# Attention value windows rebuilt as full-partition buffers, with added same-engine ordering semaphores and a semaphore increment after register-valued waits

A Trainium2 kernel in raw Bass, reviewed for correctness before it was run.

## The reference

~~~python
import jax, jax.numpy as jnp
from jax import lax
import numpy as np
D_MODEL = 1024
BATCH = 1
SEQ = 2048
DEPTH = 1
CHUNK = 64
D_MIX = D_MODEL
HEAD_DIM = 64
ATTN_WIDTH = D_MIX // 2
N_HEADS = ATTN_WIDTH // HEAD_DIM
N_KV_HEADS = 2
KV_GROUP = N_HEADS // N_KV_HEADS
WINDOW = 128
WINDOW_CHUNKS = WINDOW // CHUNK
POOL_WIDTH = D_MIX - ATTN_WIDTH
POOL_WINDOWS = (2, 4, 8, 16)
N_POOL_GROUPS = len(POOL_WINDOWS)
POOL_GROUP = POOL_WIDTH // N_POOL_GROUPS
D_FF = 2816
CONV_WIDTH = 3
NORM_EPS = 1e-6
NEG_INF = -1e30
Q_COLS = N_HEADS * HEAD_DIM
KV_COLS = N_KV_HEADS * HEAD_DIM
IN_WIDTH = Q_COLS + 2 * KV_COLS + POOL_WIDTH
kernel_name = "hybrid_swa_sink_pool_convglu"
def rms_norm(x, g):
    xf = x.astype(jnp.float32)
    y = xf * lax.rsqrt(jnp.mean(xf * xf, axis=-1, keepdims=True) + NORM_EPS)
    return y * g.astype(jnp.float32)
def shift_chunks(t, j):
    if j == 0:
        return t
    return jnp.concatenate([jnp.zeros_like(t[:, :j]), t[:, :-j]], axis=1)
def band(t):
    return jnp.concatenate([shift_chunks(t, j) for j in reversed(range(WINDOW_CHUNKS))], axis=2)
def sliding_window_sink_attention(q, k, v, sinks):
    B, S = q.shape[0], q.shape[1]
    nc = S // CHUNK
    q = q.reshape(B, nc, CHUNK, N_KV_HEADS, KV_GROUP, HEAD_DIM)
    kb = band(k.reshape(B, nc, CHUNK, N_KV_HEADS, HEAD_DIM))
    vb = band(v.astype(jnp.float32).reshape(B, nc, CHUNK, N_KV_HEADS, HEAD_DIM))
    scores = jnp.einsum('bnqkgd,bnskd->bnkgqs', q, kb) * (HEAD_DIM ** -0.5)
    chunk_idx = jnp.arange(nc)[:, None]
    key_offset = (WINDOW_CHUNKS - 1) - jnp.arange(WINDOW_CHUNKS * CHUNK)[None, :] // CHUNK
    valid = (chunk_idx - key_offset) >= 0
    scores = jnp.where(valid[None, :, None, None, None, :], scores, NEG_INF)
    sink = jnp.broadcast_to(sinks.astype(jnp.float32).reshape(1, 1, N_KV_HEADS, KV_GROUP, 1, 1),
                            scores.shape[:-1] + (1,))
    probs = jax.nn.softmax(jnp.concatenate([scores, sink], axis=-1), axis=-1)[..., :-1]
    out = jnp.einsum('bnkgqs,bnskd->bnqkgd', probs, vb)
    return out.reshape(B, S, Q_COLS)
def multiscale_pool(p, pool_w, pool_b, pool_scale):
    B, S = p.shape[0], p.shape[1]
    pf = p.astype(jnp.float32).reshape(B, S, N_POOL_GROUPS, POOL_GROUP)
    pos = jnp.arange(S)
    outs = []
    for g, w in enumerate(POOL_WINDOWS):
        xg = pf[:, :, g]
        cs = jnp.cumsum(xg, axis=1)
        cs_lag = jnp.pad(cs, ((0, 0), (w, 0), (0, 0)))[:, :S]
        count = jnp.minimum(pos + 1, w).astype(jnp.float32)[None, :, None]
        mixed = (cs - cs_lag) / count - xg
        outs.append(jnp.einsum('bsc,cd->bsd', mixed, pool_w[g].astype(jnp.float32))
                    + pool_b[g].astype(jnp.float32))
    return jnp.concatenate(outs, axis=-1) * pool_scale.astype(jnp.float32)
def conv_glu(h, w_up, conv_w, conv_b, w_down):
    S = h.shape[1]
    u = h @ w_up.astype(jnp.float32)
    u_pad = jnp.pad(u, ((0, 0), (CONV_WIDTH - 1, 0), (0, 0)))
    cw = conv_w.astype(jnp.float32)
    c = sum(u_pad[:, j:j + S] * cw[j] for j in range(CONV_WIDTH)) + conv_b.astype(jnp.float32)
    gate, val = jnp.split(c, 2, axis=-1)
    return (jax.nn.silu(gate) * val) @ w_down.astype(jnp.float32)
def setup_inputs(seed: int = 0) -> dict:
    key = jax.random.key(seed)
    ks = jax.random.split(key, 16)
    f32 = jnp.float32
    L = DEPTH
    nrm = lambda k, shape, s: jax.random.normal(k, shape, f32) * s
    return {
        "x": jax.random.normal(ks[0], (BATCH, SEQ, D_MODEL), f32),
        "norm1_g": 1.0 + nrm(ks[1], (L, D_MODEL), 0.05),
        "w_in": nrm(ks[2], (L, D_MODEL, IN_WIDTH), D_MODEL ** -0.5),
        "q_norm_g": 1.0 + nrm(ks[3], (L, HEAD_DIM), 0.05),
        "k_norm_g": 1.0 + nrm(ks[4], (L, HEAD_DIM), 0.05),
        "attn_sinks": nrm(ks[5], (L, N_HEADS), 0.5),
        "pool_w": nrm(ks[6], (L, N_POOL_GROUPS, POOL_GROUP, POOL_GROUP), POOL_GROUP ** -0.5),
        "pool_b": nrm(ks[7], (L, N_POOL_GROUPS, POOL_GROUP), 0.02),
        "pool_scale": 1.0 + nrm(ks[8], (L, POOL_WIDTH), 0.1),
        "w_out": nrm(ks[9], (L, D_MIX, D_MODEL), D_MIX ** -0.5),
        "norm2_g": 1.0 + nrm(ks[10], (L, D_MODEL), 0.05),
        "w_up": nrm(ks[11], (L, D_MODEL, 2 * D_FF), D_MODEL ** -0.5),
        "conv_w": nrm(ks[12], (L, CONV_WIDTH, 2 * D_FF), CONV_WIDTH ** -0.5),
        "conv_b": nrm(ks[13], (L, 2 * D_FF), 0.02),
        "w_down": nrm(ks[14], (L, D_FF, D_MODEL), D_FF ** -0.5),
    }
def reference(x, norm1_g, w_in, q_norm_g, k_norm_g, attn_sinks, pool_w, pool_b, pool_scale,
              w_out, norm2_g, w_up, conv_w, conv_b, w_down):
    B, S, _ = x.shape
    h_res = x.astype(jnp.float32)
    for l in range(DEPTH):
        h = rms_norm(h_res, norm1_g[l])
        proj = h @ w_in[l].astype(jnp.float32)
        q = proj[..., :Q_COLS].reshape(B, S, N_HEADS, HEAD_DIM)
        k = proj[..., Q_COLS:Q_COLS + KV_COLS].reshape(B, S, N_KV_HEADS, HEAD_DIM)
        v = proj[..., Q_COLS + KV_COLS:Q_COLS + 2 * KV_COLS].reshape(B, S, N_KV_HEADS, HEAD_DIM)
        p = proj[..., Q_COLS + 2 * KV_COLS:]
        q = rms_norm(q, q_norm_g[l])
        k = rms_norm(k, k_norm_g[l])
        a = sliding_window_sink_attention(q, k, v, attn_sinks[l])
        m = multiscale_pool(p, pool_w[l], pool_b[l], pool_scale[l])
        h_res = h_res + jnp.concatenate([a, m], axis=-1) @ w_out[l].astype(jnp.float32)
        h2 = rms_norm(h_res, norm2_g[l])
        h_res = h_res + conv_glu(h2, w_up[l], conv_w[l], conv_b[l], w_down[l])
    return h_res.astype(x.dtype)
_drawn_inputs = setup_inputs
def setup_inputs(seed=0):
    import zlib
    import numpy as np
    out = dict(_drawn_inputs(seed))
    spreads = {}
    factors = {'q_norm_g': 8.0, 'k_norm_g': 8.0, 'attn_sinks': 8.0, 'pool_b': 4.184, 'conv_b': 4.412}
    for name, (base, spread) in spreads.items():
        noise = np.random.default_rng([zlib.crc32(name.encode()), seed]).standard_normal(out[name].shape)
        drawn = base * np.exp(spread * noise) if base else spread * noise
        out[name] = __import__('jax').numpy.asarray(drawn.astype(out[name].dtype))
    for name, factor in factors.items():
        out[name] = (out[name] * factor).astype(out[name].dtype)
    return out
~~~

## The kernel before

This version failed with a data race:

~~~text
RaceCondition: Serialization hazard (Pool instruction with Q7 core 4 reading SBUF partitions 64-79 then Pool instruction with Q7 core 0 reading SBUF partitions 64-79): the earlier instruction is Pool instruction #49 and engine Pool is only synchronized with Pool instructions through #48 when the current instruction issues; two Q7 cores both reading, or both writing, the same 16 SBUF partitions at the same time can corrupt data and hang the Pool engine (seen on trn2 hardware). Make the Pool engine wait for the earlier instruction's completion before it issues the current one.
Earlier instruction:
I-8285 :  PL TensorTensor wait:S[rstd_step]>=4 out=[dt.float32@rstd_set+3:[[4, 128], [1, 1]]] in=[dt.float32@rstd_set+3:[[4, 128], [1, 1]], dt.float32@half_neg_set:[[8, 128], [1, 1]]] op=AluOpType.pow  update:S[rstd_done]++1
Current instruction:
I-8286 :  PL TensorCopy out=[dt.float32@vn_set+40960:[[640, 64], [1, 128]]] in=[dt.float32@vn_set+41472:[[640, 64], [1, 128]]]  update:S[v_kept]++1
~~~

Parts that the change does not touch are left out, as marked.

~~~python
from contextlib import ExitStack
import concourse.bass as bass
from concourse import mybir
ALU = mybir.AluOpType
ACT = mybir.ActivationFunctionType
AX = mybir.AxisListType
F32 = mybir.dt.float32
F32R = mybir.dt.float32r
P = 128
T = 512
NT = T // P
D = 1024
KT = D // P
SEQ = 2048
NB = SEQ // T
HD = 64
QC = 512
KVC = 128
FF = 2816
FT = FF // P
WINDOWS = (2, 4, 8, 16)
CARRY = 16
EPS = 1e-6
NEG = -1e30
UNIT = 1024
RAW = 2
RING = 4
GROUPS = (8, 6, 4, 4)
BASE = (0, 8, 14, 18)
ITERATION = [
# ... lines 31 to 44 left out
PROLOGUE = [s for s in ITERATION if s[0] == "A"]
EPILOGUE = [s for s in ITERATION if s[0] == "F"]
N_PRO = sum(s[3] for s in PROLOGUE)
N_ITER = sum(s[3] for s in ITERATION)
N_ALL = N_PRO + (NB - 1) * N_ITER + sum(s[3] for s in EPILOGUE)
assert N_ITER % RING == 0 and N_ITER % RAW == 0
UP_BANK = {0: 0, 8: 4, 14: 0}
DOWN_BANK = {(0, 0): 4, (0, 1): 0, (1, 0): 0, (1, 1): 4, (2, 0): 0, (2, 1): 0, (3, 0): 0, (3, 1): 4}
TURN_BANK = (4, 0)
POOL_BANK, Q_BANK, KV_BANK, HEAD_BANK = 4, 0, 4, 4
SCORE_BANK = (4, 6, 0, 2)
OUT_BANK = (4, 0)
PER = dict(
    x_loaded=16, sq_done=8, rstd_step=8, rstd_done=8, xs_ready=8, turned=16, hT_hi_done=16, hT_lo_done=16,
    p_copied=4, win_step=18, mix_ready=4, pool_done=4, m_copied=4, mT_step=4, mT_ready=4,
    q_done=3, q_squared=4, q_summed=4, q_step=4, q_rstd=4, q_scaled=4,
    kv_done=3, k_squared=4, k_summed=4, k_step=4, k_rstd=4, k_scaled=4, v_kept=1,
    kT_done=1, kT_copied=1, kT_step=1, kT_ready=1, qT_done=4, qT_hi_done=4, qT_lo_done=4,
    score_done=4, sm_step=12, shift_ready=4, exp_done=4, inv_ready=4, p_scaled=4,
    spread_done=4, PT_hi_done=4, PT_lo_done=4, v_step=4, v_ready=4, mix_done=4, aT_hi_done=4, aT_lo_done=4,
    out_done=6, out_added=8, res_copied=1,
    u_copied=FT, halo_in=FT, halo_kept=FT, conv_step=2 * FT, conv_done=FT, tanh_done=FT, silu_step=3 * FT,
    g_ready=FT, down_done=24, y_added=32, stored=16,
)
START = dict(u_copied=2, g_ready=2)
def at(name, block, k):
    return block * PER[name] + (k + START.get(name, 0))
def bass_hybrid_block(nc, x, norm1_g, w_in, q_norm_g, k_norm_g, attn_sinks, pool_w, pool_b, pool_scale,
# ... lines 73 to 79 left out
    with ExitStack() as ctx:
        def sb(name, shape, dt=F32):
            return ctx.enter_context(nc.sbuf_tensor(name, shape, dt))
        def sem(name):
            return ctx.enter_context(nc.semaphore(name))
# ... lines 85 to 90 left out
        hT_hi = sb("hT_hi", [P, KT, T], F32R)
        hT_lo = sb("hT_lo", [P, KT, T], F32R)
        g_hi = sb("g_hi", [P, 8, T], F32R)
        g_lo = sb("g_lo", [P, 8, T], F32R)
        PT_hi = sb("PT_hi", [P, 2, 4, P], F32R)
        PT_lo = sb("PT_lo", [P, 2, 4, P], F32R)
        kT_hi = sb("kT_hi", [P, NT, 2, 2, HD], F32R)
        kT_lo = sb("kT_lo", [P, NT, 2, 2, HD], F32R)
        k_keep = sb("k_keep", [P, HD])
        vn = sb("vn", [P, NT + 1, KVC])
        V_hi = sb("V_hi", [P, 2, 5, HD], F32R)
        V_lo = sb("V_lo", [P, 2, 5, HD], F32R)
        mix_hi = sb("mix_hi", [P, T], F32R)
        mix_lo = sb("mix_lo", [P, T], F32R)
        pw_hi = sb("pw_hi", [P, 4, P], F32R)
        pw_lo = sb("pw_lo", [P, 4, P], F32R)
        work = sb("work", [P, 4160])
        ub = work[:, 0:2056].rearrange("p (r s t) -> p r s t", r=2, s=2)
        cb = work[:, 2056:4104].rearrange("p (r s t) -> p r s t", r=2, s=2)
# ... lines 110 to 139 left out
        sink_exp = sb("sink_exp", [P, NT, 8])
        row_sum = sb("row_sum", [P, NT, 8])
        den = sb("den", [P, NT, 8])
        inv = sb("inv", [P, NT, 8])
        ps = ctx.enter_context(nc.psum_tensor("ps", [P, 8, 512], F32))
        S = {name: sem(name) for name in PER}
        raw_in = [sem(f"raw_in{i}") for i in range(RAW)]
        split_hi, split_lo, unit_used = sem("split_hi"), sem("split_lo"), sem("unit_used")
        const_in, const_pool, const_cleared = sem("const_in"), sem("const_pool"), sem("const_cleared")
        const_turned, const_step, const_ready = sem("const_turned"), sem("const_step"), sem("const_ready")
        vec_rows = res[:, 0, 0:256].rearrange("p (a n) -> p a n", a=2)
        pw_in = res[:, 1, 0:512].rearrange("p (g n) -> p g n", g=4)
        def as_f32(ap):
            return ap.bitcast(F32)
        def walk(engine, stages):
            def run(order, block_f, block_a, n, u):
                for side, name, args, units in order:
                    stages[name](block_a if side == "A" else block_f, n, u, *args)
                    n, u = n + units, u + units
# ... lines 159 to 169 left out
        CONST_IN = 14 * 16
        CONST_POOL = 9
        CONST_STEP, CONST_READY = 6, 4
        block = ctx.enter_context(nc.Block())
        @block.sync
        def _(sp):
            def load(n, u, k, src):
                r = (u + k) % RAW
                if not isinstance(n, int) or n + k >= RAW:
                    sp.wait_ge(split_lo, n + (k - RAW + 1))
                sp.dma_start(raw[:, r, :].rearrange("p (k n) -> p k n", k=src.shape[1]), src).then_inc(raw_in[r], 16)
            def load_x(a):
                if not first_block(a):
                    sp.wait_ge(S["xs_ready"], at("xs_ready", a - 1, 8))
                    sp.wait_ge(S["res_copied"], at("res_copied", a - 1, 1))
                sp.dma_start(x_a[:], x_v[:, bass.ds(a * NT, NT), :]).then_inc(S["x_loaded"], 16)
            def up(b, n, u, f0, count):
                with sp.Fori(0, count // 2) as j:
                    for i in range(4):
                        col = j * (2 * P) + ((f0 + i // 2) * P + (i % 2) * FF)
                        load(j * 4 + n, u, i, w_up_v[:, :, bass.ds(col, P)])
                if f0 == 0 and not last_block(b):
                    load_x(b + 1)
            def down(b, n, u, g, h):
                for k in range(GROUPS[g] // 2):
# ... lines 195 to 211 left out
            for row, a, src in [(0, 0, conv_w[0, 0]), (44, 0, conv_w[0, 1]), (88, 0, norm1_g[0]),
                                (96, 0, norm2_g[0]), (104, 0, pool_b[0].rearrange("a b -> (a b)")),
                                (108, 0, pool_scale[0]), (0, 1, conv_w[0, 2]), (44, 1, conv_b[0])]:
                v = src.rearrange("(f p) -> f p", p=P)
                sp.dma_start(vec_rows[row:row + v.shape[0], a, :], v).then_inc(const_in, 16)
            sp.dma_start(pw_in, pool_w[0].rearrange("g c d -> c g d")).then_inc(const_in, 16)
            for i in range(2):
                half = slice(i * HD, (i + 1) * HD)
                sp.dma_start(gq[half, :], q_norm_g.rearrange("o d -> d o")).then_inc(const_in, 16)
                sp.dma_start(gk_in[half, :], k_norm_g.rearrange("o d -> d o")).then_inc(const_in, 16)
            sp.dma_start(sink_row[:], attn_sinks[0:1, :].broadcast_to([P, 8])).then_inc(const_in, 16)
            walk(sp, stages_of(up=up, down=down, pool_in=pool_in, q_in=q_in, kv_in=kv_in, out=out_proj))
        @block.tensor
        def _(pe):
            def passes(out_ap, l_hi, l_lo, r_hi, r_lo, first, last):
                pe.matmul(out_ap, l_hi, r_hi, start=first, stop=False)
                pe.matmul(out_ap, l_hi, r_lo, start=False, stop=False)
                return pe.matmul(out_ap, l_lo, r_hi, start=False, stop=last)
            def by_token(n, u, units, per_unit, bank, width, left, signal, before=None):
                total = units * per_unit
                for k in range(units):
# ... lines 233 to 250 left out
            def tokens(t):
                return slice(t * P, (t + 1) * P)
            def up(b, n, u, f0, count):
                if f0 == 0:
                    pe.wait_ge(S["hT_lo_done"], at("hT_lo_done", b, 16))
                elif f0 == 8:
                    pe.wait_ge(S["y_added"], at("y_added", b, 4))
                else:
                    pe.wait_ge(S["y_added"], at("y_added", b, 12))
                with pe.Fori(0, count // 2) as j:
                    for i in range(2):
                        bank = UP_BANK[f0] + 2 * i
                        pe.wait_ge(S["u_copied"], at("u_copied", b, j * 2 + (f0 + i - 1)))
                        for s in range(2):
                            pe.wait_ge(split_lo, n + (j * 4 + (2 * i + s + 1)))
                            w = (u + 2 * i + s) % RING
                            for k in range(KT):
                                c = slice(k * P, (k + 1) * P)
                                mm = passes(ps[:, bank + s, :], w_hi[:, w, c], w_lo[:, w, c],
                                            hT_hi[:, k, :], hT_lo[:, k, :], k == 0, k == KT - 1)
                            mm.then_inc(unit_used, 1)
            def down(b, n, u, g, h):
                last = last_block(b)
                if (g, h) == (0, 1):
                    pe.wait_ge(S["u_copied"], at("u_copied", b, 8))
                elif (g, h) == (1, 0):
                    pe.wait_ge(S["y_added"], at("y_added", b, 8))
                elif (g, h) == (1, 1):
                    pe.wait_ge(S["u_copied"], at("u_copied", b, 14))
                elif (g, h) == (2, 0):
                    pe.wait_ge(S["u_copied"], at("u_copied", b, 22))
                elif (g, h) == (2, 1) and not last:
                    pe.wait_ge(S["q_scaled"], at("q_scaled", b + 1, 4))
# ... lines 284 to 287 left out
                elif (g, h) == (3, 1) and not last:
                    pe.wait_ge(S["out_added"], at("out_added", b + 1, 4))
                elif (g, h) == (3, 1):
                    pe.wait_ge(S["y_added"], at("y_added", b, 16))
                slot0 = {0: 0, 1: 0, 2: 0, 3: 4}[g]
                by_token(n, u, GROUPS[g] // 2, 2, DOWN_BANK[g, h], 512,
                         lambda i, t: (g_hi[:, slot0 + i, tokens(t)], g_lo[:, slot0 + i, tokens(t)]),
                         "down_done",
                         lambda k: pe.wait_ge(S["g_ready"], at("g_ready", b, BASE[g] + 2 * k + 2)))
            def turn(a, n, u, i):
                pe.wait_ge(S["xs_ready"], at("xs_ready", a, 4 * i + 4))
                if i == 1:
                    pe.wait_ge(S["out_added"], at("out_added", a, 8))
                elif not first_block(a):
                    pe.wait_ge(S["y_added"], at("y_added", a - 1, 16))
# ... lines 303 to 321 left out
            def q_in(a, n, u):
# ... lines 323 to 326 left out
                def pool_map(g):
                    pe.wait_ge(S["mix_ready"], at("mix_ready", a, g + 1))
                    pe.wait_ge(S["p_copied"], at("p_copied", a, g + 1))
                    passes(ps[:, POOL_BANK + g, :], pw_hi[:, g, :], pw_lo[:, g, :], mix_hi[:], mix_lo[:],
                           True, True).then_inc(S["pool_done"], 1)
                by_token(n, u, 4, 2, Q_BANK, QC, h_left, "q_done",
                         lambda k: pool_map(k - 2) if k >= 2 else None)
                pool_map(2)
                pool_map(3)
            def kv_in(a, n, u):
                pe.wait_ge(S["m_copied"], at("m_copied", a, 4))
                by_token(n, u, 2, 4, KV_BANK, 2 * KVC, h_left, "kv_done")
            def heads(a, n, u):
                pe.wait_ge(S["k_scaled"], at("k_scaled", a, 4))
                for t in range(NT):
                    mm = pe.transpose(ps[:, HEAD_BANK, tokens(t)], xs[:, t, QC:QC + KVC], ident[:])
                mm.then_inc(S["kT_done"], 1)
                pe.wait_ge(S["q_scaled"], at("q_scaled", a, 4))
                for t in range(NT):
                    if t == 3:
                        pe.wait_ge(S["kT_copied"], at("kT_copied", a, 1))
                    bank = HEAD_BANK + (1 + t) % 4
                    for j in range(4):
# ... lines 350 to 374 left out
            def mix(a, n, u, t):
                pe.wait_ge(S["PT_lo_done"], at("PT_lo_done", a, t + 1))
                pe.wait_ge(S["v_ready"], at("v_ready", a, t + 1))
                for v in range(2):
                    for c in range(2):
                        o = ps[:, SCORE_BANK[t], v * 256:(v + 1) * 256] \
                            .rearrange("p (j c q) -> p c j q", j=2, c=2)[:, c]
                        for i in range(2):
                            z = slice(2 * v + 1 - i, 2 * v + 3 - i)
                            q = slice(i * HD, (i + 1) * HD)
                            mm = passes(o, V_hi[:, c, z].rearrange("p a d -> p (a d)"),
                                        V_lo[:, c, z].rearrange("p a d -> p (a d)"),
                                        PT_hi[:, v, 2 * c:2 * c + 2, q], PT_lo[:, v, 2 * c:2 * c + 2, q],
                                        i == 0, i == 1)
                mm.then_inc(S["mix_done"], 1)
            def out_proj(a, n, u, h):
                def before(k):
                    if h == 0 and k == 0:
                        pe.wait_ge(S["mT_ready"], at("mT_ready", a, 4))
                        pe.wait_ge(S["aT_lo_done"], at("aT_lo_done", a, 2))
                    if h == 0 and k == 2:
                        pe.wait_ge(S["aT_lo_done"], at("aT_lo_done", a, 4))
                by_token(n, u, 4, 2, OUT_BANK[h], 512, lambda i, t: h_left((4 + i) % KT, t), "out_done", before)
            pe.wait_ge(const_pool, CONST_POOL)
            pe.wait_ge(const_in, CONST_IN)
            pe.transpose(ps[:, 0, 0:112], vec_rows[0:112, 0, :], ident[0:112, 0:112])
# ... lines 401 to 404 left out
        def _(act):
            def split(n, u, k):
# ... lines 407 to 411 left out
                act.wait_ge(raw_in[r], (n + m) * (16 // RAW) + (16 - r * (16 // RAW)))
                nc.scalar.activation(w_hi[:, s, :], raw[:, r, :], ACT.Copy).then_inc(split_hi, 1)
            def tile_done(name, b, k, n, units, t):
                if t < NT - 1:
# ... lines 416 to 418 left out
            def norm(a, n, u, i):
                def square(t):
                    if i == 1:
                        act.wait_ge(S["out_added"], at("out_added", a, 4 + t + 1))
                    nc.scalar.activation(xs[:, t, :], x_a[:, t, :], ACT.Square,
                                         accum_out=ss[:, t:t + 1]).then_inc(S["sq_done"], 1)
                def scale(t):
                    act.wait_ge(S["rstd_done"], at("rstd_done", a, 4 * i + t + 1))
# ... lines 427 to 442 left out
            def pool_in(a, n, u):
                if not first_block(a):
                    act.wait_ge(S["g_ready"], at("g_ready", a - 1, FT))
                    act.wait_ge(S["halo_kept"], at("halo_kept", a - 1, FT))
                for g in range(4):
                    split(n, u, g)
                    if g < 3:
                        pool_copy(a, n, g)
            def pool_copy(a, n, g):
                if g >= 2:
                    act.wait_ge(S["mix_ready"], at("mix_ready", a, g - 1))
                act.wait_ge(unit_used, n + (g + 1))
                buf, bank = pbuf[:, g % 2, :], ps[:, POOL_BANK + g, :]
                nc.scalar.activation(buf[:, 0:CARRY], p_keep[:, g, :], ACT.Copy)
                nc.scalar.activation(p_keep[:, g, :], bank[:, T - CARRY:T], ACT.Copy)
                nc.scalar.activation(buf[:, CARRY:], bank, ACT.Copy).then_inc(S["p_copied"], 1)
            def q_in(a, n, u):
                def pooled(g):
                    act.wait_ge(S["pool_done"], at("pool_done", a, g + 1))
                    nc.scalar.activation(mf[:, g, :], ps[:, POOL_BANK + g, :], ACT.Identity,
                                         bias=pbias[:, g:g + 1], scale=pscale[:, g:g + 1]
                                         ).then_inc(S["m_copied"], 1)
                def square(t):
                    tile_done("q_done", a, t + 1, n, 4, t)
                    nc.scalar.activation(xs[:, t, 0:QC], ps[:, Q_BANK + t, :], ACT.Square
# ... lines 468 to 478 left out
                square(2)
                square(3)
                pooled(3)
            def kv_in(a, n, u):
                split(n, u, 0)
                split(n, u, 1)
                act.wait_ge(S["v_kept"], at("v_kept", a, 1))
                for t in range(NT):
                    tile_done("kv_done", a, t + 1, n, 2, t)
                    nc.scalar.activation(vn[:, t + 1, :], ps[:, KV_BANK + t, KVC:2 * KVC], ACT.Copy)
                    nc.scalar.activation(xs[:, t, QC:QC + KVC], ps[:, KV_BANK + t, 0:KVC], ACT.Square
                                         ).then_inc(S["k_squared"], 1)
            def heads(a, n, u):
                act.wait_ge(S["kT_done"], at("kT_done", a, 1))
                nc.scalar.activation(kf, ps[:, HEAD_BANK, :], ACT.Copy, scale=gk[:, 0:1]
                                     ).then_inc(S["kT_copied"], 1)
                for t in range(NT):
                    act.wait_ge(S["qT_done"], at("qT_done", a, t + 1))
                    nc.scalar.activation(g_hi[:, t, :], ps[:, HEAD_BANK + (1 + t) % 4, :], ACT.Copy, scale=gq[:, 0:1]).then_inc(S["qT_hi_done"], 1)
            def scores(a, n, u, t):
                act.wait_ge(S["shift_ready"], at("shift_ready", a, t + 1))
# ... lines 500 to 506 left out
            def spread(a, n, u, t):
                act.wait_ge(S["spread_done"], at("spread_done", a, t + 1))
                bank = SCORE_BANK[t]
                nc.scalar.activation(PT_hi[:].rearrange("p v c q -> p v (c q)"), ps[:, bank:bank + 2, :],
                                     ACT.Copy).then_inc(S["PT_hi_done"], 1)
            def mix(a, n, u, t):
                act.wait_ge(S["mix_done"], at("mix_done", a, t + 1))
                nc.scalar.activation(hT_hi[:, 0:4, t * P:(t + 1) * P],
                                     ps[:, SCORE_BANK[t], :].rearrange("p (j q) -> p j q", j=4),
                                     ACT.Copy).then_inc(S["aT_hi_done"], 1)
            def out_proj(a, n, u, h):
                for k in range(4):
                    split(n, u, k)
            def up(b, n, u, f0, count):
                with act.Fori(0, count // 2) as j:
                    for i in range(2):
# ... lines 523 to 525 left out
                        split(n + j * 4, u, 2 * i + 1)
                        act.wait_ge(S["g_ready"], at("g_ready", b, f - 1))
                        nc.scalar.activation(ub[:, i, :, 2:2 + T], ps[:, bank:bank + 2, :], ACT.Copy)
                        for s in range(2):
                            col = bass.ds(f + s * FT, 1)
                            cv = nc.scalar.activation(cb[:, i, s, :], ps[:, bank + s, :], ACT.Identity,
                                                      bias=cbias[:, col], scale=cw[2][:, col])
                        cv.then_inc(S["u_copied"], 1)
                        act.wait_ge(S["conv_done"], at("conv_done", b, f + 1))
                        act.wait_ge(S["halo_kept"], at("halo_kept", b, f + 1))
# ... lines 536 to 540 left out
            def store(b, n, u):
                act.wait_ge(S["y_added"], at("y_added", b, 32))
                act.dma_start(out_v[:, bass.ds(b * NT, NT), :], res[:]).then_inc(S["stored"], 16)
            act.sem_inc(S["u_copied"], START["u_copied"])
            for k in range(RING):
                split(0, 0, k - RING)
            act.wait_ge(const_ready, CONST_READY)
            walk(act, stages_of(norm=norm, turn=turn, pool_in=pool_in, q_in=q_in, kv_in=kv_in, heads=heads,
                                scores=scores, spread=spread, mix=mix, out=out_proj, up=up, down=down,
                                store=store))
            act.wait_ge(S["stored"], at("stored", NB - 1, 16))
        @block.vector
        def _(dve):
# ... lines 554 to 566 left out
            def turn(a, n, u, i):
                for dt in range(KT):
                    dve.wait_ge(S["hT_hi_done"], at("hT_hi_done", a, 8 * i + dt + 1))
                    v.scalar_tensor_tensor(hT_lo[:, dt, :], ps[:, TURN_BANK[i] + dt % 4, :],
                                           gain[i][:, dt:dt + 1], as_f32(hT_hi[:, dt, :]),
                                           ALU.mult, ALU.subtract).then_inc(S["hT_lo_done"], 1)
            STEP0 = (0, 3, 7, 12)
            def window(a, g):
                dve.wait_ge(S["p_copied"], at("p_copied", a, g + 1))
                step, p_g = STEP0[g], pbuf[:, g % 2, :]
                src, lag = p_g, 1
                for k in range(g + 1):
                    lo = 2 * lag - 1
                    dst = sums[:, k % 2, :]
                    v.tensor_tensor(dst[:, lo:], src[:, lo:], src[:, lo - lag:T + CARRY - lag], ALU.add
                                    ).then_inc(S["win_step"], 1)
                    step += 1
                    dve.wait_ge(S["win_step"], at("win_step", a, step))
                    src, lag = dst, 2 * lag
                if first_block(a):
# ... lines 587 to 589 left out
                v.scalar_tensor_tensor(p_g[:, CARRY:], src[:, CARRY:], 1.0 / WINDOWS[g], p_g[:, CARRY:],
                                       ALU.mult, ALU.subtract).then_inc(S["win_step"], 1)
                step += 1
                if g > 0:
                    dve.wait_ge(S["pool_done"], at("pool_done", a, g))
                dve.wait_ge(S["win_step"], at("win_step", a, step))
                v.tensor_copy(mix_hi[:], p_g[:, CARRY:]).then_inc(S["win_step"], 1)
            def window_end(a, g):
                dve.wait_ge(S["win_step"], at("win_step", a, STEP0[g] + g + 3))
                v.tensor_tensor(mix_lo[:], pbuf[:, g % 2, CARRY:], as_f32(mix_hi[:]), ALU.subtract
                                ).then_inc(S["mix_ready"], 1)
            def pool_in(a, n, u):
                split(n, u, 0)
# ... lines 603 to 607 left out
            def q_in(a, n, u):
                def summed(t):
                    dve.wait_ge(S["q_squared"], at("q_squared", a, t + 1))
                    v.tensor_reduce(ss_q[:, t, :], xs[:, t, 0:QC].rearrange("p (h d) -> p h d", h=8),
                                    AX.X, ALU.add).then_inc(S["q_summed"], 1)
                def scaled(t):
                    dve.wait_ge(S["q_rstd"], at("q_rstd", a, t + 1))
# ... lines 615 to 637 left out
            def kv_in(a, n, u):
# ... lines 639 to 646 left out
                for t in range(NT):
                    dve.wait_ge(S["k_squared"], at("k_squared", a, t + 1))
                    v.tensor_reduce(ss_k[:, t, :], xs[:, t, QC:QC + KVC].rearrange("p (h d) -> p h d", h=2),
                                    AX.X, ALU.add).then_inc(S["k_summed"], 1)
                    if t:
                        scaled(t - 1)
                scaled(NT - 1)
                dve.wait_ge(S["m_copied"], at("m_copied", a, 4))
                dve.wait_ge(unit_used, n + 2)
                for g in range(4):
                    v.tensor_copy(hT_hi[:, 4 + g, :], mf[:, g, :]).then_inc(S["mT_step"], 1)
                for g in range(4):
                    dve.wait_ge(S["mT_step"], at("mT_step", a, g + 1))
                    v.tensor_tensor(hT_lo[:, 4 + g, :], mf[:, g, :], as_f32(hT_hi[:, 4 + g, :]), ALU.subtract
                                    ).then_inc(S["mT_ready"], 1)
            def heads(a, n, u):
                dve.wait_ge(S["kT_copied"], at("kT_copied", a, 1))
                even = kf.rearrange("p (t c d) -> p t c d", t=NT, c=2)[:, :, 0, :]
                odd = kf.rearrange("p (t c d) -> p t c d", t=NT, c=2)[:, :, 1, :]
                places = [((slice(0, NT), 0, 0), even), ((slice(0, NT), 1, 0), even),
                          ((slice(0, NT), 1, 1), odd), ((slice(1, NT), 0, 1), odd[:, 0:NT - 1])]
                for at_, src in places:
                    v.tensor_copy(kT_hi[:, at_[0], at_[1], at_[2]], src)
                v.tensor_copy(kT_hi[:, 0, 0, 1], k_keep[:]).then_inc(S["kT_step"], 1)
                dve.wait_ge(S["kT_step"], at("kT_step", a, 1))
                v.tensor_tensor(kT_lo[:, 0, 0, 1], k_keep[:], as_f32(kT_hi[:, 0, 0, 1]), ALU.subtract)
                for at_, src in places:
                    v.tensor_tensor(kT_lo[:, at_[0], at_[1], at_[2]], src,
                                    as_f32(kT_hi[:, at_[0], at_[1], at_[2]]), ALU.subtract)
                v.tensor_copy(k_keep[:], odd[:, NT - 1]).then_inc(S["kT_ready"], 1)
                for t in range(NT):
                    dve.wait_ge(S["qT_hi_done"], at("qT_hi_done", a, t + 1))
                    v.scalar_tensor_tensor(g_lo[:, t, :], ps[:, HEAD_BANK + (1 + t) % 4, :],
                                           gq[:, 0:1], as_f32(g_hi[:, t, :]),
                                           ALU.mult, ALU.subtract).then_inc(S["qT_lo_done"], 1)
            def inverse(a, t):
                dve.wait_ge(S["exp_done"], at("exp_done", a, t + 1))
                v.tensor_tensor(den[:, t, :], row_sum[:, t, :], sink_exp[:, t, :], ALU.add
                                ).then_inc(S["sm_step"], 1)
                dve.wait_ge(S["sm_step"], at("sm_step", a, SM_INV[t]))
                v.reciprocal(inv[:, t, :], den[:, t, :]).then_inc(S["inv_ready"], 1)
            SM_SCORE, SM_INV = (0, 2, 6, 9), (5, 6, 9, 12)
            def scores(a, n, u, t):
# ... lines 690 to 707 left out
            SM_S = (0, 2, 6, 9)
# ... lines 709 to 722 left out
            def out_proj(a, n, u, h):
                for k in range(4):
                    split(n, u, k)
                for t in range(NT):
                    tile_done("out_done", a, 3 * h + t + 1, n, 4, t)
                    c = slice(h * 512, (h + 1) * 512)
                    v.tensor_tensor(x_a[:, t, c], ps[:, OUT_BANK[h] + t, :], x_a[:, t, c], ALU.add
                                    ).then_inc(S["out_added"], 1)
            def up(b, n, u, f0, count):
                with dve.Fori(0, count // 2) as j:
                    for i in range(2):
                        f = j * 2 + (f0 + i)
                        split(n + j * 4, u, 2 * i)
                        split(n + j * 4, u, 2 * i + 1)
                        dve.wait_ge(S["u_copied"], at("u_copied", b, f + 1))
                        dve.wait_ge(S["halo_in"], at("halo_in", b, f + 1))
                        for tap in (1, 0):
                            for s in range(2):
# ... lines 741 to 756 left out
                        g_slot = bass.ds(j * 2 + i, 1)
                        v.tensor_copy(g_hi[:, g_slot, :], value.unsqueeze(1)).then_inc(S["silu_step"], 1)
                        dve.wait_ge(S["silu_step"], at("silu_step", b, f * 3 + 3))
                        v.tensor_tensor(g_lo[:, g_slot, :], value.unsqueeze(1), as_f32(g_hi[:, g_slot, :]),
                                        ALU.subtract).then_inc(S["g_ready"], 1)
            def down(b, n, u, g, h):
                if (g, h) == (0, 0):
# ... lines 764 to 782 left out
            v.tensor_copy(pw_hi[:], pw_in).then_inc(const_step, 1)
            v.tensor_scalar(gk[:], gk_in[:], HD ** -0.5, None, ALU.mult).then_inc(const_ready, 1)
            dve.wait_ge(const_turned, 1)
            v.tensor_copy(cst[:], ps[:, 0, 0:200]).then_inc(const_step, 1)
            dve.wait_ge(const_step, 6)
            v.tensor_scalar(neg_sink[:], sink[:], -1.0, None, ALU.mult).then_inc(const_ready, 1)
            v.tensor_tensor(pw_lo[:], pw_in, as_f32(pw_hi[:]), ALU.subtract).then_inc(const_ready, 1)
            v.tensor_tensor(pbias[:], pbias_in, pscale, ALU.mult).then_inc(const_ready, 1)
            dve.wait_ge(const_pool, CONST_POOL)
            walk(dve, stages_of(turn=turn, pool_in=pool_in, q_in=q_in, kv_in=kv_in, heads=heads,
                                scores=scores, spread=spread, mix=mix, out=out_proj, up=up, down=down))
        @block.gpsimd
        def _(pool):
            g = nc.gpsimd
            def inverse_root(dst, src, count, width, step, k_step, done):
                g.tensor_scalar(dst, src, 1.0 / width, EPS, ALU.mult, ALU.add).then_inc(S[step], 1)
                pool.wait_ge(S[step], k_step)
                g.tensor_tensor(dst, dst, half_neg[:, 0:count], ALU.pow).then_inc(S[done], 1)
            def norm(a, n, u, i):
                for t in range(NT):
                    pool.wait_ge(S["sq_done"], at("sq_done", a, 4 * i + t + 1))
                    inverse_root(rstd[:, t:t + 1], ss[:, t:t + 1], 1, D, "rstd_step",
                                 at("rstd_step", a, 4 * i + t + 1), "rstd_done")
                if i == 0:
                    g.tensor_copy(vn[HD:, 0, :], vn[HD:, NT, :]).then_inc(S["v_kept"], 1)
            def q_in(a, n, u):
                for t in range(NT):
                    pool.wait_ge(S["q_summed"], at("q_summed", a, t + 1))
                    inverse_root(rs_q[:, t, :], ss_q[:, t, :], 8, HD, "q_step", at("q_step", a, t + 1), "q_rstd")
            def kv_in(a, n, u):
                for t in range(NT):
                    pool.wait_ge(S["k_summed"], at("k_summed", a, t + 1))
                    inverse_root(rs_k[:, t, :], ss_k[:, t, :], 2, HD, "k_step", at("k_step", a, t + 1), "k_rstd")
            def values(a, t):
                if not (first_block(a) and t == 0):
                    pool.wait_ge(S["mix_done"], at("mix_done", a, t))
                parts = [(slice(0, HD), 0, t + 1), (slice(HD, P), 0, t), (slice(0, P), 1, t + 1)]
                for rows, c, tile in parts:
                    cp = g.tensor_copy(V_hi[rows, c, 1:4:2, :], vn[rows, tile, :].rearrange("p (v d) -> p v d", v=2))
                cp.then_inc(S["v_step"], 1)
                pool.wait_ge(S["v_step"], at("v_step", a, t + 1))
                for rows, c, tile in parts:
                    cp = g.tensor_tensor(V_lo[rows, c, 1:4:2, :],
                                         vn[rows, tile, :].rearrange("p (v d) -> p v d", v=2),
                                         as_f32(V_hi[rows, c, 1:4:2, :]), ALU.subtract)
                cp.then_inc(S["v_ready"], 1)
            def heads(a, n, u):
                values(a, 0)
            def scale_probs(a, t):
                pool.wait_ge(S["inv_ready"], at("inv_ready", a, t + 1))
                pr = xs[:, t, :].rearrange("p (i k) -> p i k", i=8)
                g.tensor_tensor(pr, pr, inv[:, t, :].unsqueeze(2).broadcast_to([P, 8, P]), ALU.mult
                                ).then_inc(S["p_scaled"], 1)
            def scores(a, n, u, t):
                if t == 1:
                    scale_probs(a, 0)
            def spread(a, n, u, t):
                if t + 1 < NT:
                    scale_probs(a, t + 1)
            def mix(a, n, u, t):
                if t + 1 < NT:
                    values(a, t + 1)
            def up(b, n, u, f0, count):
                with pool.Fori(0, count // 2) as j:
                    for i in range(2):
                        f = j * 2 + (f0 + i)
                        pool.wait_ge(S["g_ready"], at("g_ready", b, f - 1))
                        g.tensor_copy(ub[:, i, :, 0:2], halo[:, bass.ds(f, 1), :, :].squeeze(1)
                                      ).then_inc(S["halo_in"], 1)
                        pool.wait_ge(S["u_copied"], at("u_copied", b, f + 1))
                        g.tensor_copy(halo[:, bass.ds(f, 1), :, :].squeeze(1), ub[:, i, :, T:T + 2]
                                      ).then_inc(S["halo_kept"], 1)
            def keep(a, n, u):
                if not first_block(a):
                    pool.wait_ge(S["stored"], at("stored", a - 1, 16))
                pool.wait_ge(S["out_added"], at("out_added", a, 8))
                g.tensor_copy(res[:], x_a[:]).then_inc(S["res_copied"], 1)
            g.memset(ident[:], 0.0).then_inc(const_cleared, 1)
            g.memset(ratio[:], 1.0).then_inc(const_cleared, 1)
            pool.wait_ge(const_cleared, 2)
            g.affine_select(out=ident[:], in_=ident[:], compare_op=ALU.not_equal, fill=1.0, base=0,
                            pattern=[[-1, P]], channel_multiplier=1).then_inc(const_pool, 1)
            for i, w in enumerate(WINDOWS):
                for pos in range(w - 1):
                    ms = g.memset(ratio[:, i, pos:pos + 1], float(w) / (pos + 1))
            ms.then_inc(const_pool, 1)
            g.memset(half_neg[:], -0.5).then_inc(const_pool, 1)
            for ap in (k_keep[:], vn[:], p_keep[:], halo[:], as_f32(V_hi[:]), as_f32(V_lo[:])):
                g.memset(ap, 0.0).then_inc(const_pool, 1)
            pool.wait_ge(const_pool, CONST_POOL)
            walk(pool, stages_of(norm=norm, q_in=q_in, kv_in=kv_in, heads=heads, scores=scores,
                                 spread=spread, mix=mix, up=up, keep=keep))
_INS = ["x", "norm1_g", "w_in", "q_norm_g", "k_norm_g", "attn_sinks", "pool_w", "pool_b", "pool_scale",
        "w_out", "norm2_g", "w_up", "conv_w", "conv_b", "w_down"]
_OUTS = [((1, SEQ, D), "float32")]
def kernel(**inputs):
    import numpy as _np
    import concourse.bacc as _bacc
    from concourse import mybir as _mybir
# ... lines 882 to 884 left out
    for name in _INS:
        a = _np.ascontiguousarray(inputs[name])
        arrays[f"in_{name}_dram"] = a
        args.append(nc.dram_tensor(f"in_{name}_dram", a.shape, _mybir.dt.from_np(a.dtype), kind="ExternalInput").ap())
    for i, (shape, dtype) in enumerate(_OUTS):
        dt = _mybir.dt.from_np(_np.dtype(dtype))
        args.append(nc.dram_tensor(f"out_{i}_dram", shape, dt, kind="ExternalOutput").ap())
# ... lines 892 to 896 left out
~~~

## The change

The value tiles are now kept as two ready-made key windows, `v_even` and `v_odd`, which the scalar engine fills directly. Every Pool instruction can then cover all 128 partitions, with one fixed core per 16 partitions. Three carry buffers (`p_keep`, `k_keep`, `halo`) that one engine reads and later overwrites get an explicit wait between the read and the write. Register-valued waits on the SP and Pool queues, and before the tensor engine's up-projection loop, are followed by an increment of a private counter, so that each wait has its own instruction to sit on.

~~~diff
--- before.py
+++ after.py
@@ -55,12 +55,12 @@
 SCORE_BANK = (4, 6, 0, 2)
 OUT_BANK = (4, 0)
 PER = dict(
     x_loaded=16, sq_done=8, rstd_step=8, rstd_done=8, xs_ready=8, turned=16, hT_hi_done=16, hT_lo_done=16,
-    p_copied=4, win_step=18, mix_ready=4, pool_done=4, m_copied=4, mT_step=4, mT_ready=4,
+    p_carried=4, p_copied=4, win_step=18, mix_ready=4, pool_done=4, m_copied=4, mT_step=4, mT_ready=4,
     q_done=3, q_squared=4, q_summed=4, q_step=4, q_rstd=4, q_scaled=4,
     kv_done=3, k_squared=4, k_summed=4, k_step=4, k_rstd=4, k_scaled=4, v_kept=1,
-    kT_done=1, kT_copied=1, kT_step=1, kT_ready=1, qT_done=4, qT_hi_done=4, qT_lo_done=4,
+    kT_done=1, kT_copied=1, kT_step=2, kT_ready=1, qT_done=4, qT_hi_done=4, qT_lo_done=4,
     score_done=4, sm_step=12, shift_ready=4, exp_done=4, inv_ready=4, p_scaled=4,
     spread_done=4, PT_hi_done=4, PT_lo_done=4, v_step=4, v_ready=4, mix_done=4, aT_hi_done=4, aT_lo_done=4,
     out_done=6, out_added=8, res_copied=1,
     u_copied=FT, halo_in=FT, halo_kept=FT, conv_step=2 * FT, conv_done=FT, tanh_done=FT, silu_step=3 * FT,
@@ -96,9 +96,10 @@
         PT_lo = sb("PT_lo", [P, 2, 4, P], F32R)
         kT_hi = sb("kT_hi", [P, NT, 2, 2, HD], F32R)
         kT_lo = sb("kT_lo", [P, NT, 2, 2, HD], F32R)
         k_keep = sb("k_keep", [P, HD])
-        vn = sb("vn", [P, NT + 1, KVC])
+        v_odd = sb("v_odd", [P, NT, KVC])
+        v_even = sb("v_even", [P, NT + 1, KVC])
         V_hi = sb("V_hi", [P, 2, 5, HD], F32R)
         V_lo = sb("V_lo", [P, 2, 5, HD], F32R)
         mix_hi = sb("mix_hi", [P, T], F32R)
         mix_lo = sb("mix_lo", [P, T], F32R)
@@ -145,8 +146,9 @@
         S = {name: sem(name) for name in PER}
         raw_in = [sem(f"raw_in{i}") for i in range(RAW)]
         split_hi, split_lo, unit_used = sem("split_hi"), sem("split_lo"), sem("unit_used")
         const_in, const_pool, const_cleared = sem("const_in"), sem("const_pool"), sem("const_cleared")
+        sp_waited, pe_waited, pool_waited = sem("sp_waited"), sem("pe_waited"), sem("pool_waited")
         const_turned, const_step, const_ready = sem("const_turned"), sem("const_step"), sem("const_ready")
         vec_rows = res[:, 0, 0:256].rearrange("p (a n) -> p a n", a=2)
         pw_in = res[:, 1, 0:512].rearrange("p (g n) -> p g n", g=4)
         def as_f32(ap):
@@ -176,13 +178,17 @@
             def load(n, u, k, src):
                 r = (u + k) % RAW
                 if not isinstance(n, int) or n + k >= RAW:
                     sp.wait_ge(split_lo, n + (k - RAW + 1))
+                    if not isinstance(n, int):
+                        sp.sem_inc(sp_waited, 1)
                 sp.dma_start(raw[:, r, :].rearrange("p (k n) -> p k n", k=src.shape[1]), src).then_inc(raw_in[r], 16)
             def load_x(a):
                 if not first_block(a):
                     sp.wait_ge(S["xs_ready"], at("xs_ready", a - 1, 8))
+                    sp.sem_inc(sp_waited, 1)
                     sp.wait_ge(S["res_copied"], at("res_copied", a - 1, 1))
+                    sp.sem_inc(sp_waited, 1)
                 sp.dma_start(x_a[:], x_v[:, bass.ds(a * NT, NT), :]).then_inc(S["x_loaded"], 16)
             def up(b, n, u, f0, count):
                 with sp.Fori(0, count // 2) as j:
                     for i in range(4):
@@ -256,8 +262,10 @@
                 elif f0 == 8:
                     pe.wait_ge(S["y_added"], at("y_added", b, 4))
                 else:
                     pe.wait_ge(S["y_added"], at("y_added", b, 12))
+                if not isinstance(b, int):
+                    pe.sem_inc(pe_waited, 1)
                 with pe.Fori(0, count // 2) as j:
                     for i in range(2):
                         bank = UP_BANK[f0] + 2 * i
                         pe.wait_ge(S["u_copied"], at("u_copied", b, j * 2 + (f0 + i - 1)))
@@ -452,11 +460,12 @@
                 if g >= 2:
                     act.wait_ge(S["mix_ready"], at("mix_ready", a, g - 1))
                 act.wait_ge(unit_used, n + (g + 1))
                 buf, bank = pbuf[:, g % 2, :], ps[:, POOL_BANK + g, :]
-                nc.scalar.activation(buf[:, 0:CARRY], p_keep[:, g, :], ACT.Copy)
-                nc.scalar.activation(p_keep[:, g, :], bank[:, T - CARRY:T], ACT.Copy)
-                nc.scalar.activation(buf[:, CARRY:], bank, ACT.Copy).then_inc(S["p_copied"], 1)
+                nc.scalar.activation(buf[:, 0:CARRY], p_keep[:, g, :], ACT.Copy).then_inc(S["p_carried"], 1)
+                nc.scalar.activation(buf[:, CARRY:], bank, ACT.Copy)
+                act.wait_ge(S["p_carried"], at("p_carried", a, g + 1))
+                nc.scalar.activation(p_keep[:, g, :], bank[:, T - CARRY:T], ACT.Copy).then_inc(S["p_copied"], 1)
             def q_in(a, n, u):
                 def pooled(g):
                     act.wait_ge(S["pool_done"], at("pool_done", a, g + 1))
                     nc.scalar.activation(mf[:, g, :], ps[:, POOL_BANK + g, :], ACT.Identity,
@@ -484,9 +493,12 @@
                 split(n, u, 1)
                 act.wait_ge(S["v_kept"], at("v_kept", a, 1))
                 for t in range(NT):
                     tile_done("kv_done", a, t + 1, n, 2, t)
-                    nc.scalar.activation(vn[:, t + 1, :], ps[:, KV_BANK + t, KVC:2 * KVC], ACT.Copy)
+                    v_in = ps[:, KV_BANK + t, KVC:2 * KVC]
+                    nc.scalar.activation(v_odd[:, t, :], v_in, ACT.Copy)
+                    nc.scalar.activation(v_even[0:HD, t, :], v_in[0:HD], ACT.Copy)
+                    nc.scalar.activation(v_even[HD:P, t + 1, :], v_in[HD:P], ACT.Copy)
                     nc.scalar.activation(xs[:, t, QC:QC + KVC], ps[:, KV_BANK + t, 0:KVC], ACT.Square
                                          ).then_inc(S["k_squared"], 1)
             def heads(a, n, u):
                 act.wait_ge(S["kT_done"], at("kT_done", a, 1))
@@ -668,12 +680,14 @@
                 for at_, src in places:
                     v.tensor_copy(kT_hi[:, at_[0], at_[1], at_[2]], src)
                 v.tensor_copy(kT_hi[:, 0, 0, 1], k_keep[:]).then_inc(S["kT_step"], 1)
                 dve.wait_ge(S["kT_step"], at("kT_step", a, 1))
-                v.tensor_tensor(kT_lo[:, 0, 0, 1], k_keep[:], as_f32(kT_hi[:, 0, 0, 1]), ALU.subtract)
+                v.tensor_tensor(kT_lo[:, 0, 0, 1], k_keep[:], as_f32(kT_hi[:, 0, 0, 1]), ALU.subtract
+                                ).then_inc(S["kT_step"], 1)
                 for at_, src in places:
                     v.tensor_tensor(kT_lo[:, at_[0], at_[1], at_[2]], src,
                                     as_f32(kT_hi[:, at_[0], at_[1], at_[2]]), ALU.subtract)
+                dve.wait_ge(S["kT_step"], at("kT_step", a, 2))
                 v.tensor_copy(k_keep[:], odd[:, NT - 1]).then_inc(S["kT_ready"], 1)
                 for t in range(NT):
                     dve.wait_ge(S["qT_hi_done"], at("qT_hi_done", a, t + 1))
                     v.scalar_tensor_tensor(g_lo[:, t, :], ps[:, HEAD_BANK + (1 + t) % 4, :],
@@ -793,44 +807,47 @@
                                 scores=scores, spread=spread, mix=mix, out=out_proj, up=up, down=down))
         @block.gpsimd
         def _(pool):
             g = nc.gpsimd
+            def wait(semaphore, value):
+                pool.wait_ge(semaphore, value)
+                if not isinstance(value, int):
+                    pool.sem_inc(pool_waited, 1)
             def inverse_root(dst, src, count, width, step, k_step, done):
                 g.tensor_scalar(dst, src, 1.0 / width, EPS, ALU.mult, ALU.add).then_inc(S[step], 1)
-                pool.wait_ge(S[step], k_step)
+                wait(S[step], k_step)
                 g.tensor_tensor(dst, dst, half_neg[:, 0:count], ALU.pow).then_inc(S[done], 1)
             def norm(a, n, u, i):
                 for t in range(NT):
-                    pool.wait_ge(S["sq_done"], at("sq_done", a, 4 * i + t + 1))
+                    wait(S["sq_done"], at("sq_done", a, 4 * i + t + 1))
                     inverse_root(rstd[:, t:t + 1], ss[:, t:t + 1], 1, D, "rstd_step",
                                  at("rstd_step", a, 4 * i + t + 1), "rstd_done")
                 if i == 0:
-                    g.tensor_copy(vn[HD:, 0, :], vn[HD:, NT, :]).then_inc(S["v_kept"], 1)
+                    g.tensor_copy(v_even[:, 0, :], v_even[:, NT, :]).then_inc(S["v_kept"], 1)
             def q_in(a, n, u):
                 for t in range(NT):
-                    pool.wait_ge(S["q_summed"], at("q_summed", a, t + 1))
+                    wait(S["q_summed"], at("q_summed", a, t + 1))
                     inverse_root(rs_q[:, t, :], ss_q[:, t, :], 8, HD, "q_step", at("q_step", a, t + 1), "q_rstd")
             def kv_in(a, n, u):
                 for t in range(NT):
-                    pool.wait_ge(S["k_summed"], at("k_summed", a, t + 1))
+                    wait(S["k_summed"], at("k_summed", a, t + 1))
                     inverse_root(rs_k[:, t, :], ss_k[:, t, :], 2, HD, "k_step", at("k_step", a, t + 1), "k_rstd")
             def values(a, t):
                 if not (first_block(a) and t == 0):
-                    pool.wait_ge(S["mix_done"], at("mix_done", a, t))
-                parts = [(slice(0, HD), 0, t + 1), (slice(HD, P), 0, t), (slice(0, P), 1, t + 1)]
-                for rows, c, tile in parts:
-                    cp = g.tensor_copy(V_hi[rows, c, 1:4:2, :], vn[rows, tile, :].rearrange("p (v d) -> p v d", v=2))
+                    wait(S["mix_done"], at("mix_done", a, t))
+                windows = [v_even[:, t, :], v_odd[:, t, :]]
+                for c in range(2):
+                    cp = g.tensor_copy(V_hi[:, c, 1:4:2, :], windows[c].rearrange("p (v d) -> p v d", v=2))
                 cp.then_inc(S["v_step"], 1)
-                pool.wait_ge(S["v_step"], at("v_step", a, t + 1))
-                for rows, c, tile in parts:
-                    cp = g.tensor_tensor(V_lo[rows, c, 1:4:2, :],
-                                         vn[rows, tile, :].rearrange("p (v d) -> p v d", v=2),
-                                         as_f32(V_hi[rows, c, 1:4:2, :]), ALU.subtract)
+                wait(S["v_step"], at("v_step", a, t + 1))
+                for c in range(2):
+                    cp = g.tensor_tensor(V_lo[:, c, 1:4:2, :], windows[c].rearrange("p (v d) -> p v d", v=2),
+                                         as_f32(V_hi[:, c, 1:4:2, :]), ALU.subtract)
                 cp.then_inc(S["v_ready"], 1)
             def heads(a, n, u):
                 values(a, 0)
             def scale_probs(a, t):
-                pool.wait_ge(S["inv_ready"], at("inv_ready", a, t + 1))
+                wait(S["inv_ready"], at("inv_ready", a, t + 1))
                 pr = xs[:, t, :].rearrange("p (i k) -> p i k", i=8)
                 g.tensor_tensor(pr, pr, inv[:, t, :].unsqueeze(2).broadcast_to([P, 8, P]), ALU.mult
                                 ).then_inc(S["p_scaled"], 1)
             def scores(a, n, u, t):
@@ -845,32 +862,33 @@
             def up(b, n, u, f0, count):
                 with pool.Fori(0, count // 2) as j:
                     for i in range(2):
                         f = j * 2 + (f0 + i)
-                        pool.wait_ge(S["g_ready"], at("g_ready", b, f - 1))
+                        wait(S["g_ready"], at("g_ready", b, f - 1))
                         g.tensor_copy(ub[:, i, :, 0:2], halo[:, bass.ds(f, 1), :, :].squeeze(1)
                                       ).then_inc(S["halo_in"], 1)
-                        pool.wait_ge(S["u_copied"], at("u_copied", b, f + 1))
+                        wait(S["u_copied"], at("u_copied", b, f + 1))
+                        wait(S["halo_in"], at("halo_in", b, f + 1))
                         g.tensor_copy(halo[:, bass.ds(f, 1), :, :].squeeze(1), ub[:, i, :, T:T + 2]
                                       ).then_inc(S["halo_kept"], 1)
             def keep(a, n, u):
                 if not first_block(a):
-                    pool.wait_ge(S["stored"], at("stored", a - 1, 16))
-                pool.wait_ge(S["out_added"], at("out_added", a, 8))
+                    wait(S["stored"], at("stored", a - 1, 16))
+                wait(S["out_added"], at("out_added", a, 8))
                 g.tensor_copy(res[:], x_a[:]).then_inc(S["res_copied"], 1)
             g.memset(ident[:], 0.0).then_inc(const_cleared, 1)
             g.memset(ratio[:], 1.0).then_inc(const_cleared, 1)
-            pool.wait_ge(const_cleared, 2)
+            wait(const_cleared, 2)
             g.affine_select(out=ident[:], in_=ident[:], compare_op=ALU.not_equal, fill=1.0, base=0,
                             pattern=[[-1, P]], channel_multiplier=1).then_inc(const_pool, 1)
             for i, w in enumerate(WINDOWS):
                 for pos in range(w - 1):
                     ms = g.memset(ratio[:, i, pos:pos + 1], float(w) / (pos + 1))
             ms.then_inc(const_pool, 1)
             g.memset(half_neg[:], -0.5).then_inc(const_pool, 1)
-            for ap in (k_keep[:], vn[:], p_keep[:], halo[:], as_f32(V_hi[:]), as_f32(V_lo[:])):
+            for ap in (k_keep[:], v_even[:], p_keep[:], halo[:], as_f32(V_hi[:]), as_f32(V_lo[:])):
                 g.memset(ap, 0.0).then_inc(const_pool, 1)
-            pool.wait_ge(const_pool, CONST_POOL)
+            wait(const_pool, CONST_POOL)
             walk(pool, stages_of(norm=norm, q_in=q_in, kv_in=kv_in, heads=heads, scores=scores,
                                  spread=spread, mix=mix, up=up, keep=keep))
 _INS = ["x", "norm1_g", "w_in", "q_norm_g", "k_norm_g", "attn_sinks", "pool_w", "pool_b", "pool_scale",
         "w_out", "norm2_g", "w_up", "conv_w", "conv_b", "w_down"]
~~~

## The check

The check is the build for the chip, then a run in the instruction-level simulator with its race detector on. The run must end, and the outputs must be finite and agree with the reference within bounds. The ways it can end:

A. it passes
B. a data race: two accesses to the same memory (SBUF, PSUM or DRAM) that nothing orders, a PSUM bank conflict among them
C. a semaphore race: a wait that different increments can meet, or an increment or clear that is not ordered with a wait and can change what the wait sees
D. deadlock or hang: instructions wait on each other for ever, whether the build finds the cycle, the simulator stops, or the run times out
E. NaN or inf turns up in an output or on the way
F. wrong values: finite, but they differ from the reference by more than the check allows
G. a read of memory that was never written or still holds another tile's data, or an access out of bounds
H. the build refuses the kernel: no space, an operand or instruction that the hardware rules do not allow, or a check of the builder such as low-precision accumulation
I. the chip stops the program with an error

## The review, before the run

**Pool core mapping.** The old failure came from `vn[HD:, 0, :]`, a 64-partition Pool copy. Its replacement, `g.tensor_copy(v_even[:, 0, :], v_even[:, NT, :])`, spans 128 partitions. The two windows in `values` do too. The other Pool operands shown (`rstd`, `rs_q`, `rs_k`, `xs`, `ub`, `halo`, `res` and the memsets among them) all start at partition 0 and use `[:]`. No Pool operand on a partial partition range remains in the code shown.

**Window contents.**
- The old even window was rows 0–63 of tile t and rows 64–127 of tile t-1.
- ACT now writes `v_even[0:HD, t, :]` and `v_even[HD:P, t + 1, :]`, so slot t holds exactly that pair. `v_odd[:, t, :]` is the whole tile.
- This matches the `kT_hi` places: even with the previous odd chunk for c=0, even with the same tile's odd chunk for c=1.
- Slot NT rows 0–63 are written only by the memset. They are copied to slot 0 as zeros, and ACT overwrites them at t=0. `v_odd` has no memset but is fully written before use.

**Ordering of the value buffers.**
- ACT waits `v_kept` before it writes, which protects the slot-0 and slot-NT copy.
- Pool has waited for all four `k_summed` before `values(a, 0)`. Those follow `k_squared`, which ACT signals after its three value copies.
- In the next block ACT is behind `mix_done`, hence `v_ready`, hence all Pool reads.
- The `V_hi` rewrite waits `mix_done(a, t)`. `V_lo` waits `v_step`, which the c=1 copy raises once per tile: 4 per block, as in `PER`.

**`p_keep`.** `p_carried` rises once per group, 4 per block, and is waited at `4a+g+1`. `p_copied` stays on the last of the three activations, now the `p_keep` write. That covers both writes to `buf` and both PSUM reads before `pool_map` overwrites the bank.

**`k_keep`.** `kT_step=2`: the copy gives 2a+1 and the first subtraction 2a+2. The two waits ask for exactly those values, and the second precedes the `k_keep` write.

**`halo`.** `halo_in` rises once per f, and Pool waits for `22b+f+1` after raising it itself. This cannot block. Nothing earlier in ACT or DVE depends on `halo_kept` for the same f before Pool can reach it.

**Private counters.** Nothing waits on `sp_waited`, `pe_waited` or `pool_waited`, so no wait can be met by the wrong increment. Totals stay in the hundreds. `PER` holds 64 names, so the semaphore count is under the 256 on the core, of which some are reserved.

**Space.** The value buffers grow by 2048 bytes per partition.
- The declared large buffers give about 115 KiB.
- Taking the unseen `x_a`, `res`, `xs`, `raw`, `w_hi` and `w_lo` as 16+16+16+8+16+16 KiB, the sum is about 202 KiB.
- Small tensors add an estimated 3–4 KiB, against the roughly 208 KiB the Trainium skill's SBUF page gives as usable. It is tight but should fit.
- `pbuf`, `sums` and `mf` come to 1056+1056+2048 = 4160 floats, exactly the size of `work`, so they are probably views of it.

**PSUM.** The extra ACT reads of `KV_BANK + t` all precede `k_squared` for that tile. DVE reads the bank only after `k_rstd`, so the two do not meet on one bank.

**Pool overwriting `work` at f=0.** The `g_ready` wait is weak there (`22b+1`). Pool has already passed `norm(a, 1)`, whose `sq_done` follows `out_added`, so the pool buffers in `work` are free.

**Numerics.** The split into high and low parts is unchanged, and the same values reach `V_hi` and `V_lo`.

**Least trust.** The earlier run stopped in the first block's norm, so everything after it is unproven under the detector. The softmax lines in DVE `scores`, the ratio correction in `window`, and the reuse of `PT_hi` and `kf` are partly unseen. One unguarded read-then-overwrite there would be a data race. The visible cases of that kind are all closed.

Chances: A 56%, B 20%, C 4%, D 4%, E 1%, F 6%, G 2%, H 6%, I 1%.

Forecast: A

## The result

The version passed the check.

## Why

**The earlier failure.** The tool named Pool instruction #49, the `pow` that waits for the fourth `rstd_step` (`S[rstd_step]>=4`: block 0, `i=0`, `t=3`). Core 4 read partitions 64-79 there. The following copy read them with core 0. That copy was `g.tensor_copy(vn[HD:, 0, :], vn[HD:, NT, :])`, 64 partitions starting at 64 (40960 / 640 = 64). An operand that starts at partition 64 was thus served from core 0 up.

The new copy, `g.tensor_copy(v_even[:, 0, :], v_even[:, NT, :])`, starts at partition 0 and covers 128, as do both windows in `values`. No Pool operand in the code slices its partitions any more, so those that span 128 give 64-79 to the same core. Changing only the copy in `norm` would have left the `slice(HD, P)` parts of `values` with the same kind of operand. That variant was not run.

**Window contents.** ACT writes tile t's upper rows to slot t+1 with `v_even[HD:P, t + 1, :]` and its lower rows to slot t. Slot t therefore holds the even chunk of tile t and the odd chunk of tile t-1, which is the layout of `kT_hi` for c=0. Writing both halves to slot t would pair wrong keys and values, giving finite wrong numbers.

The memset moved to `v_even[:]`. Without it, block 0's copy of slot NT would read memory never written.

**Order on the windows.** ACT waits `v_kept` before it fills them. Pool starts `values(a, 0)` after all four `k_summed`, which DVE raises after `k_squared`, and ACT raises that after its three value copies. Before the next block's fill, ACT has waited `mix_done`. PE raises that only after `v_ready`, which follows Pool's last window read.

**Counts.**
- `kT_step` rises twice per block, and its waits ask for 2a+1 and 2a+2. With `PER` left at 1, block 1's waits would have been 2 and 3. Block 0 alone reaches 2, so the first of them could be met early.
- `p_carried` rises once per group and is waited at 4a+g+1, between the read of `p_keep` and its overwrite.
- `halo_in` reaches 22b+f+1 by Pool's own increment, on an instruction issued before Pool waits for it, so the wait cannot block for ever.
- No shown line waits on `sp_waited`, `pe_waited` or `pool_waited`, so they cannot satisfy another wait.

**PSUM.** `p_copied` is still on the last of the three activations, which is now the `p_keep` write that reads `bank[:, T - CARRY:T]`. The PE waits it in `pool_map` before it overwrites that bank. Left on the copy to `buf[:, CARRY:]`, now the middle activation, it would no longer have covered ACT's last read of the bank.

**What the evidence does not settle.** The earlier run stopped in block 0's first `norm`, so it says nothing about `p_keep`, `k_keep` or `halo`. Whether the detector would have refused them without the new waits was not run. No run shows what the three private counters are needed for. The pass is the only evidence for the lines left out, among them most of DVE `scores`.

## On a chip

The tool message says the old core overlap was seen on trn2 hardware to be able to corrupt data and hang the Pool engine; no chip run of the new version is shown. The Trainium skill's ScalarE page gives a measured error of up to 165 ULP for `exp` on inputs in [1,2), and nothing shown says whether the simulator reproduces those tables.

## The review in hindsight

The forecast was right. The deciding step was to take the tool's pairing of core and partition and test every Pool operand against it: "No Pool operand on a partial partition range remains in the code shown." It then compared the new window layout with the `kT_hi` places and counted `kT_step`, `p_carried` and `halo_in` against `PER`, which checked places where the change could have broken values or order.

At least one statement went further than the printed code. "DVE reads the bank only after `k_rstd`" describes `scaled` in DVE `kv_in`, whose body is left out; it is likely by analogy with `q_in` but should have been marked as inferred. The 20% kept for a data race was tied to unseen lines and to an earlier run that had stopped early, which is what the evidence then allowed.

## What to carry to other kernels

When a Pool instruction starts at a partition other than 0, check which core serves which partitions against its neighbours. The tool refused such an instruction behind a full-partition one with no wait between them, and the version whose Pool operands all start at partition 0 passed. When a semaphore gains an increment per trip, change its per-block count together with every wait computed from it. When a signal moves to another instruction, check that it still follows every read and write it stands for.
